# Transformer layer: gated delta-rule mixer, short convolution and Winograd-style feed-forward block

A Trainium2 kernel in Tile, and a series of changes to it. Each change is traced through the code, then its result is given.

The kernel walks the 17 token tiles in five groups; for each group 28 projection blocks run as hi/lo `F32R` matmul triples into `psd` banks, and `finish_block` evacuates each block and may return a `later`. The loop files every `later`, and `plan` files its stages, in `events`, keyed by step `3 * slot + s`, so the order in which work is traced follows those step numbers. `o_tile` then applies the output projection and norms per tile and stores `x2d` and `hTd` in DRAM. The feed-forward part reads `hTd` back by group, forms seven block combinations for a seven-product multiplication, and the down projection sums the products in `acc` tiles before `finish` normalises, adds `x2d` and stores `y`. Semaphores come from the traced reads and writes; slots come from the pools' tags and `bufs`, and `issue_after` adds some extra order on single engines.

## The inputs

The reference program's inputs, by name, type and shape:

~~~text
x_prompt: float32 [1, 2048, 1024]
x_sample: float32 [8, 16, 1024]
cache_gdn_conv: float32 [1, 8, 3, 1536]
state_gdn: float32 [1, 8, 4, 128, 128]
cache_sc_conv: float32 [1, 8, 2, 512]
norm_mix_pre: float32 [1, 1024]
w_in: float32 [1, 1024, 3592]
conv_qkv_w: float32 [1, 4, 1536]
a_log: float32 [1, 4]
dt_bias: float32 [1, 4]
gdn_norm_w: float32 [1, 128]
conv_sc_w: float32 [1, 3, 512]
w_o: float32 [1, 1024, 1024]
norm_mix_post: float32 [1, 1024]
norm_ffn_pre: float32 [1, 1024]
w_gate: float32 [1, 1024, 2816]
w_up: float32 [1, 1024, 2816]
w_down: float32 [1, 2816, 1024]
norm_ffn_post: float32 [1, 1024]
~~~

## The kernel

This version passes the check below. Parts that the changes do not touch are left out, as marked.

~~~python
from contextlib import ExitStack
import numpy as np
import concourse.bass as bass
import concourse.tile as tile
from concourse import mybir
from concourse._compat import with_exitstack
F32 = mybir.dt.float32
F32R = mybir.dt.float32r
BF16 = mybir.dt.bfloat16
AF = mybir.ActivationFunctionType
ALU = mybir.AluOpType
PSUM = bass.MemoryType.PSUM
DRAM = bass.MemoryType.DRAM
P = 128
D = 1024
KD = D // P
H = 4
DFF = 2816
NF = DFF // P
NT = 17
SAMPLE = 16
NS = 8
LS = 16
EPS = 1e-6
NEG = -1.0e30
GROUPS = [[0, 1, 2], [3, 4, 5, 6], [7, 8, 9, 10], [11, 12, 16], [13, 14, 15]]
PLACE = {t: (gi, i) for gi, g in enumerate(GROUPS) for i, t in enumerate(g)}
MAXT = max(len(g) for g in GROUPS)
W1 = MAXT * P
WF = max(W1, 2 * P + NS * (LS + 3))
RAWG = -1
AX = mybir.AxisListType
BLOCKS = [(kind, h) for kind in "kvqz" for h in range(H)] + [(kind, b) for b in range(4) for kind in "CHB"]
SEQS = ([0, 12, 1, 13, 2, 14, 3, 15, 8, 16, 9, 17, 10, 18, 11, 19, 4, 20, 5, 21, 6, 7, *range(22, 28)],
        [*range(0, 4), *range(8, 12), *range(12, 16), *range(4, 8), *range(16, 28)])
PLAN = {0: (13, 18, 20, 26, 34, 35, 39, 53, (64, 67, 69, 71), 73),
        3: (6, 12, 15, 22, 17, 27, 31, 47, (51, 54, 57, 59), 61),
        4: (6, 12, 15, 20, 17, 24, 29, 42, (45, 48, 50, 52), 55)}
TLS = True
O_SPLIT = 8
NPD, NPT, NPG = 3, 2, 2
NR, NKV, NACC = 3, 2, 3
XKB = 4
NHX = 2
NWB = 12
NDA = 6
NDR = 4
NWE = 4
NSP = 2
NDQ = 12
NDW = 21
FGROUPS = [list(range(0, 6)), list(range(6, 12)), list(range(12, 17))]
FPLACE = {t: (gi, i) for gi, g in enumerate(FGROUPS) for i, t in enumerate(g)}
FCHUNKS = [range(0, 4), range(4, 8), range(8, 12), range(12, 16), range(16, 22)]
FCH = {f: (ch, kk) for ch, c in enumerate(FCHUNKS) for kk, f in enumerate(c)}
CONSTS = {"ident": (0, 128), "ones": (128, 256), "tri_p": (256, 384), "tri_s": (384, 512),
          "blk_s": (512, 640), "smask": (640, 648), "neg_p": (648, 776), "neg_s": (776, 904)}
NCONST = 1416
# ... lines 59 to 102 left out
):
    nc = tc.nc
    V, A, G, T = nc.vector, nc.scalar, nc.gpsimd, nc.tensor
    const = ctx.enter_context(tc.tile_pool(name="const", bufs=1))
    dram = ctx.enter_context(tc.tile_pool(name="dram", bufs=1, space=DRAM))
    mixo = [dram.tile([P, H, P], F32, name=f"mixo{t}") for t in range(NT)]
    mixs = [dram.tile([P, 4, len(g) * P], F32, name=f"mixs{gi}") for gi, g in enumerate(GROUPS)]
    wsplit = [dram.tile([P, 2, KD, P], F32, name=f"wsplit{j}") for j in range(28)]
    hTd = [dram.tile([P, KD, len(g) * P], F32, name=f"hTd{gi}") for gi, g in enumerate(FGROUPS)]
    partd = [[dram.tile([len(g) // 2, P, 7, len(c) // 2, P], F32, name=f"partd{gi}_{ch}") for ch, c in enumerate(FCHUNKS)]
             for gi, g in enumerate(FGROUPS)]
    lastd = [dram.tile([P, 2, len(c) // 2, P], F32, name=f"lastd{ch}") for ch, c in enumerate(FCHUNKS)]
    fsplit = [dram.tile([P, 7, 2, 512], F32, name=f"fsplit{f}") for f in range(NF)]
    x2d = [dram.tile([P, D], F32, name=f"x2d{t}") for t in range(NT)]
    cst = const.tile([P, 904], F32, name="cst")
# ... lines 118 to 121 left out
    vec = const.tile([P, 17], F32, name="vec")
# ... lines 123 to 126 left out
    neghalf = const.tile([P, 4 * MAXT], F32, name="neghalf")
    V.memset(neghalf, -0.5)
    half = const.tile([P, 4 * MAXT], F32, name="half")
    V.memset(half, 0.5)
    def rstd(small, ss, n, scale, eps, tag):
        m = small.tile([P, n], F32, tag=tag[0] + "m", name=tag + "m")
        V.tensor_scalar(out=m, in0=ss, scalar1=scale, scalar2=eps, op0=ALU.mult, op1=ALU.add)
        r = small.tile([P, n], F32, tag=tag + "r", name=tag + "r")
        G.tensor_tensor(out=r, in0=m, in1=neghalf[:, :n], op=ALU.pow)
        return r
    def mm3(ps, pairs):
        n = len(pairs)
        for i, (l, r) in enumerate(pairs):
            T.matmul(ps, l, r, start=(i == 0), stop=(i == n - 1))
    ps_o, ps_a = ExitStack(), ExitStack()
    ps_p = ctx.enter_context(ExitStack())
    with ExitStack() as ph:
        psd = ps_p.enter_context(tc.tile_pool(name="psd", bufs=NPD, space=PSUM))
        pst = ps_p.enter_context(tc.tile_pool(name="pst", bufs=NPT, space=PSUM))
        gp = ph.enter_context(tc.tile_pool(name="gdn", bufs=1))
        wk = ph.enter_context(tc.tile_pool(name="wk", bufs=1))
        small = ph.enter_context(tc.tile_pool(name="small", bufs=2))
        def obank():
            return pso.tile([P, 512], F32, tag="o", name="obank")
        def tbank():
            return pst.tile([P, 512], F32, tag="t", name="tbank")
        def bank():
            return psg.tile([P, 512], F32, tag="g", name="gbank")
        S_init = gp.tile([P, H, P], F32, tag="S", name="S_init", bufs=2)
        V.memset(S_init, 0.0)
        now = {"S": S_init}
        junko = gp.tile([P, P], BF16, name="junko")
        U = gp.tile([P, MAXT, H, P], F32, name="U")
        AU = gp.tile([P, MAXT, H, P], F32, name="AU")
# ... lines 161 to 163 left out
        psg = inner.enter_context(tc.tile_pool(name="psg", bufs=NPG, space=PSUM))
        pso = inner.enter_context(tc.tile_pool(name="pso", bufs=8 - NPD - NPT - NPG, space=PSUM))
        hp = inner.enter_context(tc.tile_pool(name="hp", bufs=KD + NHX))
        wp = inner.enter_context(tc.tile_pool(name="wp", bufs=2))
        cp = inner.enter_context(tc.tile_pool(name="cp", bufs=2))
        h4 = lambda a: a.rearrange("p (h d) -> p h d", h=H)
        sl = lambda a: a.rearrange("p (s l) -> p s l", s=NS)
        def bc(a):
            return a.unsqueeze(2).broadcast_to([P, H, P])
        def xbuf():
            return cp.tile([P, W1], F32, tag="xk", name="xk", bufs=XKB)
        def spread(r, n):
# ... lines 176 to 181 left out
            rb = small.tile([P, W1], F32, tag="rb", name="rb")
            A.copy(rb[:, :c], ps[:, :c])
            return rb
        def split(xk, k, c, hi, lo):
            h = hp.tile([P, W1], F32R, tag="hi", name="hi")
            l = hp.tile([P, W1], F32R, tag="lo", name="lo")
            mark["hi"] = A.activation(h[:, :c], xk[:, :c], AF.Copy, scale=g_pre[:, k:k + 1])
            V.scalar_tensor_tensor(l[:, :c], xk[:, :c], g_pre[:, k:k + 1],
                                   h[:, :c].bitcast(F32), op0=ALU.mult, op1=ALU.subtract)
            hi.append(h)
            lo.append(l)
        def x_rows_load(tiles, i, nx):
            if not i:
                nx["ss"] = small.tile([P, 2 * MAXT], F32, tag="xss", name="xss")
            nx["xt"] = []
            for q in range(2):
                xt = cp.tile([P, W1], F32, tag="x", name="xt")
# ... lines 199 to 201 left out
        def x_rows(i, nx):
            for q, xt in enumerate(nx["xt"]):
                acc = nx["ss"][:, q * MAXT + i:q * MAXT + i + 1]
                with tc.issue_after(mark["A"].ins):
                    A.activation(xt, xt, AF.Square, accum_out=acc)
        def x_spread(tiles, nx):
            n = len(tiles)
            ss = nx["ss"]
            V.tensor_add(ss[:, :n], ss[:, :n], ss[:, MAXT:MAXT + n])
            nx["rb"] = spread(rstd(small, ss[:, :n], n, 1.0 / D, EPS, "x"), n)
            nx["hi"], nx["lo"], nx["xk"] = [], [], []
        def x_load(tiles, k, nx):
            c, (gi, _) = len(tiles) * P, PLACE[tiles[0]]
            xk = xbuf() if k < KD - 2 else cp.tile([P, W1], F32, tag="x", name="xt")
            o = sum(len(g) for g in GROUPS[:gi]) * P
            with tc.issue_after(wloads[-1].ins):
                nc.sync.dma_start(out=xk[:, :c], in_=xT[k, :, o:o + c])
            nx["xk"].append(xk)
        def x_norm(tiles, k, nx):
            c, xk = len(tiles) * P, nx["xk"][k]
            with tc.issue_after(mark["V"].ins):
                V.tensor_mul(xk[:, :c], xk[:, :c], nx["rb"][:, :c])
        def x_split(tiles, k, nx):
            split(nx["xk"][k], k, len(tiles) * P, nx["hi"], nx["lo"])
        wloads = []
        stores = []
        def weights(j, gi):
            w2 = wp.tile([P, 2, KD, P], F32R, tag="w2", name="w2", bufs=3)
# ... lines 230 to 236 left out
            wr = wp.tile([P, KD, P], F32, tag="wr", name="wr", bufs=2)
# ... lines 238 to 251 left out
        def fetch():
            if order:
                j, gi = order.pop(0)
                pending.append((j, *weights(j, gi)))
        def matmuls(ps, w, hi, lo, c, ks):
            wh, wl = w
            for k in ks:
                for l, r in ((wh, hi), (wh, lo), (wl, hi)):
                    T.matmul(ps[:, :c], l[:, k, :], r[k][:, :c], start=(k == 0 and r is hi and l is wh), stop=(k == KD - 1 and l is wl))
        def taps(acc, raw, w, n):
            for d in range(n - 1):
                r = V.scalar_tensor_tensor(acc, raw(d), w[:, d:d + 1], acc, op0=ALU.mult, op1=ALU.add)
            return r
        def evacuate(out, src, rb, a, b):
            if rb is None:
                A.copy(out, src)
            else:
                V.tensor_mul(out, src, rb[:, a:b] if len(out.shape) == 2 else sl(rb[:, a:b]))
        def segments(flat, pc, o, n):
            return flat[:, pc + o:pc + o + NS * n].rearrange("p (s x) -> p s x", s=NS)
        def conv_qkv(tiles, ci, ps, dst, rb):
# ... lines 273 to 276 left out
            acc = cp.tile([P, WF], F32, tag="acc", name="acc", bufs=NACC)
            R = cp.tile([P, 3 + WF], F32, tag="R", name="R", bufs=NR)
# ... lines 279 to 296 left out
        def turned(src, n):
            ps = tbank()
            for i in range(n):
                T.transpose(ps[:, i * P:(i + 1) * P], src[:, i * P:(i + 1) * P], ident)
            return ps, ps[:, :n * P].rearrange("p (t d) -> p t d", d=P)
        def sumsq(ps, n, ss, h):
            sq = cp.tile([P, W1], F32, tag="cs", name="sq")
            A.activation(sq[:, :n * P], ps[:, :n * P], AF.Square)
            V.tensor_reduce(out=ss[:, :4 * n].rearrange("p (t h) -> p h t", h=H)[:, h], in_=sq[:, :n * P].rearrange("p (t d) -> p t d", d=P),
                            axis=AX.X, op=ALU.add)
        def sm(nm, w=4 * MAXT):
            return small.tile([P, w], F32, tag=nm, name=nm)
        def finish_block(j, ps, g):
# ... lines 310 to 313 left out
            if kind == "k":
                o = gp.tile([P, W1], F32, tag="kT", name="kT", bufs=H)
                conv_qkv(tiles, 4 + h, ps, o, rb)
                g["kT"].append(o)
                def later():
                    tb, t3 = turned(o, n)
                    sumsq(tb, n, g["ssk"], h)
                    A.copy(g["kt"][:, h, :n], t3)
                return later
            if kind == "q":
                o = gp.tile([P, W1], F32, tag="qT", name="qT", bufs=H)
                conv_qkv(tiles, h, ps, o, rb)
                g["qT"].append(o)
                def later():
                    tb, _ = turned(o, n)
                    sumsq(tb, n, g["ssq"], h)
                return later
            if kind == "v":
                raw = cp.tile([P, W1], F32, tag="vraw", name="vraw", bufs=NKV)
                conv_qkv(tiles, 8 + h, ps, raw, rb)
                def later():
                    _, t3 = turned(raw, n)
                    for i in range(n):
                        A.activation(g["vt"][:, h, i], t3[:, i], AF.Copy, scale=g["rt"][:, 4 * i + h:4 * i + h + 1])
# ... lines 338 to 346 left out
            if kind == "C":
                g["cs"] = cs = cp.tile([P, W1], F32, tag="cs", name="cs")
# ... lines 349 to 352 left out
            if kind == "H":
                cs = g["cs"]
                g["acc"] = acc = cp.tile([P, WF], F32, tag="acc", name="acc", bufs=NACC)
                u = cp.tile([P, 3 + WF], F32, tag="R", name="u", bufs=NR)
# ... lines 357 to 368 left out
            if kind == "B":
                acc = g["acc"]
                last = h == 3 and g["gi"] + 1 == len(GROUPS)
                yo = wk.tile([P, W1], F32, tag="ye", name="yo") if last else cp.tile([P, W1], F32, tag="cs", name="yo")
# ... lines 373 to 381 left out
        def gate_matmuls(hi, lo, n):
            ps = bank()
            mm3(ps[:16, :n * P], [(wba[:, k, :], v[k][:, :n * P]) for k in range(KD) for v in (hi, lo)])
            return ps
        def gate_products(g, ps=None):
            n, c = g["n"], g["n"] * P
            ps = ps or gate_matmuls(g["hi"], g["lo"], n)
# ... lines 389 to 451 left out
        def gate_decay(g):
# ... lines 453 to 456 left out
            rw = small.tile([4 * MAXT, P], F32, tag="rw", name="rw", bufs=1)
            V.tensor_scalar_mul(rw[:m], ps[:m, :P], -1.0)
            grow = dram.tile([4 * MAXT, P], F32, name=f"grow{g['gi']}")
            nc.scalar.dma_start(out=grow[:m], in_=rw[:m])
            g["dt"] = dt = gp.tile([P, MAXT, H, P], F32, tag="dt", name="dt")
            nc.sync.dma_start(out=dt[:, :n].rearrange("p t h c -> p (t h) c"), in_=grow[:m].partition_broadcast(P))
        def decay_mask(g):
            dt, nG = g["dt"], g["nG"]
            with tc.issue_after(mark["V"].ins):
                for i, t in enumerate(g["tiles"]):
                    for h in range(H):
                        V.scalar_tensor_tensor(dt[:, i, h, :], dt[:, i, h, :], nG[:, 4 * i + h:4 * i + h + 1],
                                               neg_s if t == SAMPLE else neg_p, op0=ALU.add, op1=ALU.add)
            A.activation(dt[:, :g["n"]], dt[:, :g["n"]], AF.Exp)
        def decay_scale(g, i):
            dt = g["dt"][:, i]
            V.tensor_mul(dt, dt, bc(g["c2"][:, 4 * i:4 * i + 4]))
# ... lines 474 to 482 left out
        def pair_keys(g, i):
            c = slice(i * P, (i + 1) * P)
            ps = bank()
            for h in range(H):
                T.matmul(ps[:, h * P:(h + 1) * P], g["kT"][h][:, c], g["kT"][h][:, c], start=True, stop=True)
            V.tensor_mul(AU[:, i], h4(ps), g["dt"][:, i])
        def pair_queries(g, i):
            c = slice(i * P, (i + 1) * P)
            ps = bank()
            for h in range(H):
                T.matmul(ps[:, h * P:(h + 1) * P], g["kT"][h][:, c], g["qT"][h][:, c], start=True, stop=True)
            V.tensor_mul(g["dt"][:, i], h4(ps), g["dt"][:, i])
        def solve_load(g):
            n = g["n"]
            As, Ts = (wk.tile([P, NS * (P + LS)], F32, tag=nm, name=nm) for nm in ("As", "Ts"))
            Ts = Ts[:, :512]
            nc.sync.dma_start(out=Ts, in_=half_eye)
            pk = wk.tile([P, H, P], F32, tag="kl", name="pk").rearrange("p h c -> p (h c)").rearrange("p (i x) -> p i x", i=32)
# ... lines 501 to 510 left out
        def solve(g, js):
            As, Ts = g["As"], g["Ts"]
            for j in js:
                pr = wk.tile([P, 256], F32, tag="pr", name="pr")
# ... lines 515 to 519 left out
        def solve_store(g):
            utd = wk.tile([P, NS * (P + LS)], F32, tag="As", name="utd")
            ud, td = (utd[:, 512 * q:512 * q + 512].rearrange("p (x c) -> p x c", c=32) for q in range(2))
            V.transpose(td.rearrange("p x (k e) -> p k e x", e=2), g["Ts"].rearrange("p i c -> p c i"))
            V.transpose(ud, td)
            g.update(ud=ud.rearrange("p (t h) c -> p t h c", h=H), td=td.rearrange("p (t h) c -> p t h c", h=H))
        def level_a(g):
# ... lines 527 to 537 left out
            xs = wk.tile([P, NS * (P + LS)], F32, tag="Ts", name="xs")[:, :1024].rearrange("p (t h c) -> p t h c", t=MAXT, h=H)
# ... lines 539 to 561 left out
        LO, HI = slice(0, 64), slice(64, 128)
        def halves(npr):
            return [(a, min(2, npr - a)) for a in range(0, npr, 2)]
        def level_c(g):
            xs = wk.tile([P, NS * (P + LS)], F32, tag="Ts", name="xs")[:, :1024].rearrange("p (t h c) -> p t h c", t=MAXT, h=H)
# ... lines 567 to 583 left out
        def out_norm(g, i, o):
            sso = small.tile([P, H], F32, tag="sso", name="sso")
            for h in range(H):
                A.activation(junko, o[:, h, :], AF.Square, accum_out=sso[:, h:h + 1])
            e = small.tile([P, H], F32, tag="sqe", name="sqe")
# ... lines 589 to 593 left out
        def out_turn(g, i, o):
# ... lines 595 to 597 left out
            ot = wk.tile([P, H, P], F32, tag="ot", name="ot")
# ... lines 599 to 603 left out
        def tail_keys(g, i):
            kl = wk.tile([P, H, P], F32, tag="kl", name="kl")
            for h in range(H):
                A.activation(kl[:, h], g["kt"][:, h, i], AF.Copy, scale=g["tl"][:, 4 * i + h:4 * i + h + 1])
            return kl
        def chunk(g, i):
            c = slice(i * P, (i + 1) * P)
            S = now["S"]
# ... lines 612 to 614 left out
            r = wk.tile([P, H, P], F32, tag="r", name="r")
# ... lines 616 to 622 left out
            o = wk.tile([P, H, P], F32, tag="o", name="o", bufs=2)
# ... lines 624 to 630 left out
            yt = wk.tile([P, H, P], F32, tag="yt", name="yt")
# ... lines 632 to 636 left out
            Sn = gp.tile([P, H, P], F32, tag="S", name="S", bufs=2)
# ... lines 638 to 650 left out
        def sample_start(g, i):
            kz, qz = (wk.tile([P, NS * (P + LS)], F32, tag=tg, name=nm).rearrange("p (s x) -> p s x", s=NS)
# ... lines 653 to 657 left out
            smp.update(kz=kz, qz=qz, kl=kl, neG=g["neG"][:, 4 * i:4 * i + 4], r=g["vt"][:, :, MAXT - 1], yt=[q[:, W1 - P:] for q in g["qT"]],
                       o=g["sz"][:, :, W1 - P:], ye=[g["dt"][:, MAXT - 1],
                                                     wk.tile([P, H, P], F32, tag="ye", name="ye")])
        def sample_head(g, i, h):
            c = slice(i * P, (i + 1) * P)
            st = wk.tile([P, NS, P], F32, tag="st", name="st", bufs=2)
# ... lines 664 to 696 left out
        def new_group(gi, hi, lo, rb):
            tiles = GROUPS[gi]
            g = dict(gi=gi, tiles=tiles, n=len(tiles), npr=sum(t != SAMPLE for t in tiles), hi=hi, lo=lo, rb=rb,
                     kT=[], qT=[], dt=[], ssk=sm("ssk"), ssq=sm("ssq"),
                     kt=gp.tile([P, H, MAXT, P], F32, tag="kt", name="kt"),
                     vt=gp.tile([P, H, MAXT, P], F32, tag="vt", name="vt"),
                     sz=gp.tile([P, H, W1], F32, tag="sz", name="sz"))
            return g
        def plan(g, nx, events):
            gi, n, npr = g["gi"], g["n"], g["npr"]
            def at(t, f, *a):
                events.setdefault(t, []).append(lambda: f(*a))
            def thread(ts, gen):
                for t in ts:
                    at(t, next, gen, None)
# ... lines 712 to 755 left out
            else:
                at(64, ahead, g)
        def ahead(g):
            kt, vt, sz = (g[nm][:, :, MAXT - 1] if nm != "sz" else g[nm][:, :, W1 - P:] for nm in ("kt", "vt", "sz"))
            early_w[:] = [(U[:, MAXT - 1], AU[:, MAXT - 1]), (g["dt"][:, MAXT - 1], kt)]
# ... lines 761 to 767 left out
        def next_rows(gi, nx):
            tiles = GROUPS[gi]
            for k in range(NHX, KD):
                x_split(tiles, k, nx)
# ... lines 772 to 777 left out
        firsts = [psd.tile([P, 512], F32, tag="d", name="dbank") for _ in range(NPD)]
# ... lines 779 to 811 left out
        cw = gp.tile([P, 12, 4], F32, name="cw")
        scw = gp.tile([P, 4, 3], F32, name="scw")
        nc.scalar.dma_start(out=cw, in_=conv_w)
        nc.scalar.dma_start(out=scw, in_=sc_w)
        cch = gp.tile([P, 12, NS, 3], F32, name="cch")
        sch = gp.tile([P, 4, NS, 2], F32, name="sch")
        nc.scalar.dma_start(out=cch, in_=cache_c)
        nc.scalar.dma_start(out=sch, in_=cache_s)
        hist = gp.tile([P, 12, 3], F32, name="hist")
        shist = gp.tile([P, 4, 2], F32, name="shist")
        G.memset(hist, 0.0)
        G.memset(shist, 0.0)
        al = gp.tile([P, 4], F32, name="al")
        nega = gp.tile([P, 4], F32, name="nega")
# ... lines 826 to 828 left out
        gsct = gp.tile([16, 1], F32, name="gsct")
        nc.scalar.dma_start(out=gsct, in_=gsc)
        gbia = gp.tile([16, 1], F32, name="gbia")
        V.memset(gbia, 0.0)
        nc.scalar.dma_start(out=gbia[4:8, :], in_=gates[1].unsqueeze(1))
        wba_r = gp.tile([P, KD, 8], F32, name="wba_r")
        nc.scalar.dma_start(out=wba_r, in_=w_ba)
        inputs.close()
        wba = gp.tile([P, KD, 16], F32R, name="wba")
# ... lines 838 to 841 left out
        rb2 = small.tile([P, W1], F32, tag="rb2", name="rb2", bufs=1)
# ... lines 843 to 845 left out
        for gi, tiles in enumerate(GROUPS):
            g = new_group(gi, hi, lo, rb)
            if gi == 0:
                g["rb2"] = rb2
            nx = {} if gi + 1 < len(GROUPS) else None
            plan(g, nx, events)
            c = len(tiles) * P
            for slot, j in enumerate(SEQS[gi > 0]):
                jj, *w = pending.pop(0)
                assert jj == j
                early = gi == 0 and slot < NPD
                ps = firsts[slot] if early else psd.tile([P, 512], F32, tag="d", name="dbank")
                for s, ks in enumerate((range(0, 3), range(3, 6), range(6, 8))):
                    if not early:
                        matmuls(ps, w, hi, lo, c, ks)
                    if s == 2:
                        later = finish_block(j, ps, g)
                        if later:
                            wait = 10 - n if gi else 7 if BLOCKS[j][0] == "v" else 13
                            events.setdefault(3 * slot + wait, []).insert(0, later)
                        fetch()
                        if gi == 0 and slot == 0:
                            gate_products(g, gps)
                    for f in events.pop(3 * slot + s, ()):
                        f()
            if nx is not None:
                next_rows(gi + 1, nx)
                hi, lo, rb = nx["hi"], nx["lo"], None
            events = {t - 3 * len(BLOCKS): f for t, f in events.items()}
            if SAMPLE in tiles:
                nc.scalar.dma_start(out=conv_s, in_=cch)
# ... lines 877 to 885 left out
        op = ps_o.enter_context(tc.tile_pool(name="op", bufs=1, reuse_waits="tile", side="right"))
        oa = ps_a.enter_context(tc.tile_pool(name="oa", bufs=1, reuse_waits="tile", side="right"))
        pft = ps_p.enter_context(tc.tile_pool(name="pft", bufs=3, space=PSUM, reuse_waits="tile"))
        gpost = op.tile([P, D], F32, name="gpost")
        ojunk = op.tile([P, 512], BF16, name="ojunk")
        spare = [op.tile([P, D], F32, tag="hx", name="hx"), op.tile([P, KD, P], F32, tag="ht", name="ht"),
                 oa.tile([P, KD, P], F32, tag="mr", name="mr")]
        wo = {k: [oa.tile([P, D], F32R, name=f"{nm}{k}") for nm in ("woh", "wol")] for k in reversed(range(KD))}
        woh, wol = ([wo[k][q] for k in range(KD)] for q in range(2))
        ready_m = []
        def mix_split(v):
            mh = oa.tile([P, KD // 2, P], F32R, tag="mh", name="mh", bufs=3)
            ml = oa.tile([P, KD // 2, P], F32R, tag="ml", name="ml", bufs=3)
            A.copy(mh, v)
            V.tensor_sub(ml, v, mh.bitcast(F32))
            return mh, ml
        for k in range(KD):
            wh, wl = wo[k]
# ... lines 904 to 908 left out
            else:
                wr = op.tile([P, D], F32, tag="xo", name="wor", bufs=2)
# ... lines 911 to 913 left out
            if k < 2:
                ready_m.append(mix_split(early_m[k]))
        for a, b in last_stores:
            nc.sync.dma_start(out=a, in_=b)
        nc.sync.dma_start(out=gpost, in_=rows_[0].partition_broadcast(P))
        def o_load(t):
            mr = None
            if t:
                m = oa.tile([P, KD, P], F32, tag="mr", name="mr") if t > 1 else spare[2]
                mr = m[:, 0:4], m[:, 4:8]
                nc.sync.dma_start(out=mr[0], in_=mixo[t])
                gi, i = PLACE[t]
                nc.sync.dma_start(out=mr[1], in_=mixs[gi][:, :, i * P:(i + 1) * P])
            xt = op.tile([P, D], F32, tag="xo", name="xo", bufs=2)
            nc.sync.dma_start(out=xt, in_=x[t])
            return mr, xt
        ahead = []
        def o_tile(t):
            mr, xt = ahead.pop() if ahead else o_load(t)
            pss = [psd.tile([P, 512], F32, tag="d", name="dbank"), tbank()]
            for kh in range(2):
                mh, ml = mix_split(mr[kh]) if t else ready_m[kh]
                for j in range(4):
                    k = 4 * kh + j
                    for ci, (m_, w_) in enumerate(((mh, woh), (mh, wol), (ml, woh))):
                        for n in range(2):
                            T.matmul(pss[n], m_[:, j, :], w_[k][:, n * 512:(n + 1) * 512],
                                     start=(k == 0 and ci == 0), stop=(k == KD - 1 and ci == 2))
            ss = op.tile([P, 4], F32, tag="oss", name="oss", bufs=2)
            for n in range(2):
                A.activation(ojunk, pss[n], AF.Square, accum_out=ss[:, n:n + 1])
            V.tensor_add(ss[:, 0:1], ss[:, 0:1], ss[:, 1:2])
            r = rstd(op, ss[:, 0:1], 1, 1.0 / D, EPS, "ox")
            for n in range(2):
                c = slice(n * 512, (n + 1) * 512)
                V.scalar_tensor_tensor(pss[n], pss[n], r, gpost[:, c], op0=ALU.mult, op1=ALU.mult)
                V.tensor_add(xt[:, c], xt[:, c], pss[n])
            nc.scalar.dma_start(out=x2d[t], in_=xt)
            for n in range(2):
                A.activation(ojunk, xt[:, n * 512:(n + 1) * 512], AF.Square, accum_out=ss[:, 2 + n:3 + n])
            V.tensor_add(ss[:, 2:3], ss[:, 2:3], ss[:, 3:4])
            r = rstd(op, ss[:, 2:3], 1, 1.0 / D, EPS, "oy")
            hx = op.tile([P, D], F32, tag="hx", name="hx") if t else spare[0]
            V.tensor_scalar_mul(hx, xt, r)
            ht = op.tile([P, KD, P], F32, tag="ht", name="ht") if t else spare[1]
            for n in range(2):
                ps = pft.tile([P, 512], F32, tag="t", name="ftbank")
                for q in range(4):
                    k = 4 * n + q
                    T.transpose(ps[:, q * P:(q + 1) * P], hx[:, k * P:(k + 1) * P], ident)
                V.tensor_mul(ht[:, 4 * n:4 * n + 4, :], ps.rearrange("p (k c) -> p k c", k=4),
                             g_ffn[:, 4 * n:4 * n + 4].unsqueeze(2).broadcast_to([P, 4, P]))
            gi, i = FPLACE[t]
            nc.scalar.dma_start(out=hTd[gi][:, :, i * P:(i + 1) * P], in_=ht)
        for t in range(O_SPLIT):
            o_tile(t)
        ahead.append(o_load(O_SPLIT))
    nbank = [0]
    def fbank():
        i = nbank[0] % 8
        nbank[0] += 1
        pool, tag = (psd, "d") if i < NPD else (pst, "t") if i < NPD + NPT else (pft, "t")
        return pool.tile([P, 512], F32, tag=tag, name="fbank")
    dring, dprep, cast, wl = {}, [], [], []
    def down_chunk(ch):
        c = len(FCHUNKS[ch]) // 2
        def load(q):
            r = []
            for f in (FCHUNKS[ch][2 * q], FCHUNKS[ch][2 * q + 1]):
                t = dr.tile([P, D], F32, tag="dr", name="dr", bufs=4)
                with tc.issue_after(wl[0].ins) if not dring else ExitStack():
                    nc.sync.dma_start(out=t, in_=w_dn[f])
                r += [t[:, :512], t[:, 512:]]
            return r
        def part(i, q):
            b11, b12, b21, b22 = raw[q]
            if i == 1:
                V.tensor_sub(b11, b12, b11)
            elif i == 2:
                V.tensor_sub(b12, b22, b12)
            elif i == 3:
                V.tensor_sub(b11, b22, b11)
            elif i == 5:
                V.tensor_sub(b11, b11, b21)
            v = (b11, b11, b12, b11, b21, b11, b22)[i]
            n = len(dring)
            m = n % NDW
            pool, b = (dr, NDR) if m < NDR else (da, NDQ) if m < NDR + NDQ else (dn, NDW - NDR - NDQ)
            w = pool.tile([P, 2, 512], F32R, tag="dw", name="dw", bufs=b)
            with tc.issue_after(cast[0].ins) if cast else ExitStack():
                A.copy(w[:, 0], v)
            e = V if n % 3 == 2 else G
            e.tensor_tensor(out=w[:, 1], in0=v, in1=w[:, 0].bitcast(F32), op=ALU.subtract)
            dring[ch, i, q] = w
        raw = {}
        for lo in range(0, c, 2):
            qs = range(lo, min(lo + 2, c))
            for q in qs:
                raw[q] = load(q)
                yield
            for i in range(7):
                for q in qs:
                    part(i, q)
                    yield
    def prep_step(n):
        for _ in range(n):
            if dprep:
                try:
                    next(dprep[0])
                except StopIteration:
                    dprep.pop(0)
    dorder = range(len(FCHUNKS))
    late = ctx.enter_context(ExitStack())
    KH = KD // 2
    PARTS = ("B11", "T3", "T1", "T2", "B21", "T4", "B22")
    HW = max(len(g) for g in FGROUPS) * P // 2
    with ExitStack() as ph:
        fp = ph.enter_context(tc.tile_pool(name="fp", bufs=1, reuse_waits="tile"))
        def ffn_load(gi, fs):
            hw = len(FGROUPS[gi]) * P // 2
            for k in range(KD):
                h = fs.tile([P, 2 * HW], F32, tag="h", name="fh", bufs=KD)
                nc.sync.dma_start(out=h[:, :2 * hw], in_=hTd[gi][:, k, :])
                yield h
        def blocks(gi, hs, k):
            hw = len(FGROUPS[gi]) * P // 2
            return hs[k][:, :hw], hs[k][:, hw:2 * hw], hs[KH + k][:, :hw], hs[KH + k][:, hw:2 * hw]
        def ffn_sums(gi, hs, fs):
            hw = len(FGROUPS[gi]) * P // 2
            t3, t2 = [], []
            for k in range(KH):
                b11, b12, b21, b22 = blocks(gi, hs, k)
                t3.append(fs.tile([P, HW], F32, tag="t3", name="ft3", bufs=KH)[:, :hw])
                V.tensor_sub(t3[k], b22, b12)
                V.tensor_sub(b12, b12, b11)
                if gi:
                    t2.append(fs.tile([P, HW], F32, tag="t2", name="ft2", bufs=KH)[:, :hw])
                    V.tensor_sub(t2[k], b22, b12)
                else:
                    t2.append(b12)
            return t3, t2
        def ffn_prep(gi, hs, sums):
            hw = len(FGROUPS[gi]) * P // 2
            t3, t2 = sums
            X = {nm: ([], []) for nm in PARTS}
            for nm in PARTS:
                for k in range(KH):
                    b11, b12, b21, b22 = blocks(gi, hs, k)
                    if nm == "T2" and not gi:
                        V.tensor_sub(b12, b22, b12)
                    elif nm == "T4":
                        V.tensor_sub(t2[k], b21, t2[k])
                    v = {"B11": b11, "B21": b21, "B22": b22, "T3": t3[k], "T1": b12}.get(nm, t2[k])
                    h = fp.tile([P, HW], F32R, tag=f"xh{nm}{k}", name="xh")
                    l = fp.tile([P, HW], F32R, tag=f"xl{nm}{k}", name="xl")
                    A.copy(h[:, :hw], v)
                    (G if k == 0 and not gi else V).tensor_tensor(
                        out=l[:, :hw], in0=v, in1=h[:, :hw].bitcast(F32), op=ALU.subtract)
                    X[nm][0].append(h)
                    X[nm][1].append(l)
                yield X
        with tc.tile_pool(name="fs", bufs=1, reuse_waits="tile") as fs:
            hs = list(ffn_load(0, fs))
            prep = ffn_prep(0, hs, ffn_sums(0, hs, fs))
            for t in range(O_SPLIT, O_SPLIT + len(PARTS)):
                hid = next(prep)
                o_tile(t)
        fe = ph.enter_context(tc.tile_pool(name="fe", bufs=1, reuse_waits="tile"))
        nw = [0]
        def wpair():
            pool, b = (fe, NWE) if nw[0] % NWB < NWE else (fb, NWB - NWE)
            nw[0] += 1
            return pool.tile([P, 2, 512], F32R, tag="w", name="fw", bufs=b)
        def gu_weights(gi, f):
            pool = fb if (gi * NF + f) % 2 else fe
            rg = pool.tile([P, D], F32, tag="rg", name="rg")
            ru = pool.tile([P, D], F32, tag="ru", name="ru")
# ... lines 1091 to 1099 left out
            else:
                nc.sync.dma_start(out=rg, in_=w_gu[f, 0].rearrange("p k c -> p (k c)"))
                wl[:] = [nc.sync.dma_start(out=ru, in_=w_gu[f, 1].rearrange("p k c -> p (k c)"))]
                s = [fe.tile([P, 512], F32, tag=nm, name=nm) for nm in ("sA", "sB", "sC", "sD")]
# ... lines 1104 to 1119 left out
        def ffetch(n=7):
            if n == 7 and not forder:
                return
            if not fpend or len(fpend[-1][2]) == 7:
                gi, f = forder.pop(0)
                fpend.append((gi, f, [], gu_weights(gi, f)))
            for _ in range(n):
                fpend[-1][2].append(next(fpend[-1][3]))
# ... lines 1128 to 1149 left out
        fb = ph.enter_context(tc.tile_pool(name="fb", bufs=1, reuse_waits="tile"))
        ps_o.close()
        side = ExitStack()
        fd = side.enter_context(tc.tile_pool(name="fd", bufs=1, reuse_waits="tile", side="right"))
        ffetch(7 - NWE)
        def gate_up(gi, f, X, banks):
# ... lines 1156 to 1158 left out
            def ct(nm):
                return fb.tile([P, HW], F32, tag=nm, name=nm)[:, :hw]
# ... lines 1161 to 1182 left out
            if kk % 2 == 0:
                a11 = fb.tile([P, HW], F32, tag="a11", name="a11", bufs=2)
                a21 = fb.tile([P, HW], F32, tag="a21", name="a21", bufs=2)
                held[gi] = a11, a21
                v1, v2 = a11[:, :hw], a21[:, :hw]
            else:
                a11, a21 = held[gi]
                pt = fb.tile([P, 6, HW], F32, tag="pt", name="pt")
# ... lines 1191 to 1208 left out
        for gi in range(len(FGROUPS)):
# ... lines 1210 to 1213 left out
            for f in range(NF):
# ... lines 1215 to 1221 left out
                elif f == 10:
                    side.close()
                    dr = late.enter_context(tc.tile_pool(name="dr", bufs=1, reuse_waits="tile", side="right"))
                    c = len(FCHUNKS[0]) // 2
                    a = dr.tile([P, 2, c * P], F32, name="ar0")
                    with tc.issue_after(wl[0].ins):
                        nc.sync.dma_start(out=a, in_=partd[0][0][0, :, 0:2].rearrange("p i q c -> p i (q c)"))
                    first_parts = [dr.tile([P, 2, c * P], F32R, name=f"as0{i}") for i in range(2)]
# ... lines 1230 to 1236 left out
    with ExitStack() as ph:
        da = ph.enter_context(tc.tile_pool(name="da", bufs=1, reuse_waits="tile"))
        dn = ph.enter_context(tc.tile_pool(name="dn", bufs=1, reuse_waits="tile"))
        MC = max(len(c) for c in FCHUNKS)
        def acc_add(dst, ps, eng=V):
            if eng is V:
                V.tensor_add(dst, dst, ps)
            else:
                G.tensor_tensor(out=dst, in0=dst, in1=ps, op=ALU.add)
        def rows(u):
            gi, j = u
            g, hw = FGROUPS[gi][0] * P, len(FGROUPS[gi]) * P // 2
            n = P if j < len(FGROUPS[gi]) // 2 else 64
            return [(g + j * P, n), (g + hw + j * P, n)]
        yr = y.rearrange("t p d -> (t p) d")
        def load_x2(xt, p0, r0, n):
            while n:
                t, o = divmod(r0, P)
                m = min(n, P - o)
                nc.sync.dma_start(out=xt[p0:p0 + m], in_=x2d[t][o:o + m])
                p0, r0, n = p0 + m, r0 + m, n - m
        def split(v, e, first=False):
            n = v.shape[-1]
            a = da.tile([P, 2, MC * P // 2], F32R, tag="as", name="as", bufs=NDA)
            ins = A.copy(a[:, 0, :n], v)
            if first:
                cast[:] = [ins]
            e.tensor_tensor(out=a[:, 1, :n], in0=v, in1=a[:, 0, :n].bitcast(F32), op=ALU.subtract)
            return a
        def load_parts(src, lo, hi):
            n = src.shape[-2] * P
            a = da.tile([P, 4, MC * P // 2], F32, tag="ar", name="ar", bufs=3)
            nc.sync.dma_start(out=a[:, :hi - lo, :n], in_=src[:, lo:hi].rearrange("p i q c -> p i (q c)"))
            return [a[:, i, :n] for i in range(hi - lo)]
        def product(ps, ch, a, i, start):
            c = len(FCHUNKS[ch]) // 2
            while (ch, i, c - 1) not in dring:
                prep_step(1)
            for q in range(c):
                w = dring[ch, i, q]
                for ci, (x_, y_) in enumerate(((0, 0), (0, 1), (1, 0))):
                    T.matmul(ps, a[:, x_, q * P:(q + 1) * P], w[:, y_], start=(start and q == 0 and ci == 0),
                             stop=(q == c - 1 and ci == 2), skip_group_check=True)
        def finish(v, places, tail=False, hold=False):
            xt = dr.tile([P, D], F32, tag="dr", name="xr", bufs=4)
            for p0, (r0, n) in places:
                load_x2(xt, p0, r0, n)
            ss = dn.tile([P, 2], F32, tag="ss2", name="fss2", bufs=2)
            for h in range(2):
                A.activation(junk, v[:, h], AF.Square, accum_out=ss[:, h:h + 1])
            V.tensor_add(ss[:, 0:1], ss[:, 0:1], ss[:, 1:2])
            r = rstd(dn, ss[:, 0:1], 1, 1.0 / D, EPS, "f3" if tail else "f2")
            for h in range(2):
                ins = V.tensor_mul(v[:, h], v[:, h], gpo[:, 512 * h:512 * h + 512])
            def rest(h, ins=None):
                c = slice(512 * h, 512 * h + 512)
                with tc.issue_after(ins.ins) if ins else ExitStack():
                    ins = V.scalar_tensor_tensor(xt[:, c], v[:, h], r, xt[:, c], op0=ALU.mult, op1=ALU.add)
                for p0, (r0, n) in places:
                    (nc.sync if h else nc.scalar).dma_start(out=yr[r0:r0 + n, c], in_=xt[p0:p0 + n, c])
                return ins
            if hold:
                held_rows.append(rest)
                return
            for h in range(2):
                if tail:
                    held_rows[0](h, ins)
                ins = rest(h)
        def evac(dst, ps, ch):
            if ch == 0:
                A.copy(dst, ps)
            else:
                acc_add(dst, ps)
        def down_pair(ch, u, last):
# ... lines 1311 to 1316 left out
            if u not in acc:
                acc[u] = dn.tile([P, 4, 512], F32, name=f"acc{gi}_{j}")
            a1, a3, a2, a4 = (acc[u][:, i] for i in range(4))
            b1, b2, b3, b4 = (fbank() for _ in range(4))
            for i, (b, mid, dst) in enumerate(((b1, True, a4), (b2, True, a4), (b3, True, a4), (b4, True, a4),
                                               (b1, False, a1), (b2, False, a2), (b3, False, a3))):
                product(b, ch, ready[i] if i < len(ready) else split(parts[i], V if i in ((0,) if end else (0, 3)) else G, bool(ready)), i, mid)
                if dst is a4 and i:
                    acc_add(a4, b)
                else:
                    evac(dst, b, ch)
                if last:
                    prep_step(c)
            cast.clear()
            if end:
                V.tensor_sub(a2, a4, a2)
                V.tensor_sub(a3, a4, a3)
                r1, r2 = rows(u)
                finish(acc[u][:, 0:2], [(0, r1)])
                finish(acc[u][:, 2:4], [(0, r2)], hold=last)
        def down_single(ch, u):
            src = lastd[ch]
            a1, a2 = load_parts(src, 0, 2)
            if u not in acc:
                acc[u] = dn.tile([P, 2, 512], F32, name="accs")
            c1, c2 = acc[u][:, 0], acc[u][:, 1]
            b1, b2 = fbank(), fbank()
            a1, a2 = split(a1, V), split(a2, V)
            product(b1, ch, a1, 0, True)
            product(b2, ch, a1, 1, True)
            evac(c2, b1, ch)
            product(b1, ch, a2, 4, False)
            product(b2, ch, a2, 6, False)
            end = ch == len(FCHUNKS) - 1
            with tc.high_priority() if end else ExitStack():
                evac(c1, b1, ch)
                acc_add(c2, b2)
            if end:
                r1, r2 = rows(u)
                finish(acc[u], [(0, r1), (64, r2)], True)
        pairs = [(gi, j) for gi, g in enumerate(FGROUPS) for j in range(len(g) // 2)]
        single = (len(FGROUPS) - 1, len(FGROUPS[-1]) // 2)
        acc, held_rows = {}, []
        for ch, chunk in enumerate(FCHUNKS):
            end = ch == len(FCHUNKS) - 1
            if ch == 1:
                gpo = dn.tile([P, D], F32, name="gpo")
                nc.sync.dma_start(out=gpo, in_=rows_[1].partition_broadcast(P))
                junk = dn.tile([P, 512], BF16, name="junkd")
            spare = 0 if end else NDW - 7 * (len(chunk) // 2) + 2
            for k, u in enumerate(pairs):
                down_pair(ch, u, k == len(pairs) - 1)
                if k == 0 and not end:
                    down_single(ch, single)
                elif 2 <= k <= 6:
                    prep_step(spare * (k - 1) // 5 - spare * (k - 2) // 5)
            if end:
                down_single(ch, single)
def pack(i):
    f = {k: np.asarray(v) for k, v in i.items()}
    a = {}
    a["x"] = np.concatenate([f["x_prompt"].reshape(16, P, D), f["x_sample"].reshape(1, P, D)])
    xt = a["x"].reshape(NT * P, D).T.reshape(KD, P, NT * P)
    a["xT"] = np.concatenate([xt[:, :, t * P:(t + 1) * P] for g in GROUPS for t in g], axis=2)
    a["xs0"] = a["xT"][:, :, :len(GROUPS[0]) * P]
    w = f["w_in"][0]
# ... lines 1383 to 1405 left out
_OUTS = [("y", (NT, P, D)), ("conv_p", (P, 12, 3)), ("sc_p", (P, 4, 2)), ("state_p", (P, H, P)),
         ("conv_s", (P, 12, NS, 3)), ("sc_s", (P, 4, NS, 2)), ("state_s", (NS, H, P, P))]
def kernel(**inputs):
# ... lines 1409 to 1412 left out
    for name, a in pack(inputs).items():
        arrays[f"in_{name}"] = a
        args.append(nc.dram_tensor(f"in_{name}", a.shape, mybir.dt.from_np(a.dtype), kind="ExternalInput").ap())
    for name, shape in _OUTS:
        args.append(nc.dram_tensor(f"out_{name}", shape, F32, kind="ExternalOutput").ap())
# ... lines 1418 to 1432 left out
~~~

## The check

Each version is built for the chip and then run in the instruction-level simulator with its race detector on. The run must end, and the outputs must be finite and agree with the reference within bounds. A version can fail by a data race (a PSUM bank conflict among them), a semaphore race, a deadlock, NaN or inf, wrong values, a read of memory that it has not written, or a refusal by the build. The simulator fills memory that was never written with NaN and refuses most reads of bytes that still belong to an earlier tile. Tile gives a tile its slot at its first write; tiles of one tag take their slots in the order in which the code first writes them, while other ready work may be reordered; a deadlock over slots is found when the kernel is built.

## Change 1, to the kernel above

~~~diff
--- before.py
+++ after.py
@@ -1285,7 +1285,7 @@
             for h in range(2):
                 A.activation(junk, v[:, h], AF.Square, accum_out=ss[:, h:h + 1])
             V.tensor_add(ss[:, 0:1], ss[:, 0:1], ss[:, 1:2])
-            r = rstd(dn, ss[:, 0:1], 1, 1.0 / D, EPS, "f3" if tail else "f2")
+            r = rstd(dn, ss[:, 0:1], 1, 1.0 / D, EPS, "f2")
             for h in range(2):
                 ins = V.tensor_mul(v[:, h], v[:, h], gpo[:, 512 * h:512 * h + 512])
             def rest(h, ins=None):
~~~

The change gives the `rstd` call in `finish` the tag "f2" for every row set, where the tail call used "f3". Two things are to be checked: whether the one `f2r` slot in `dn` can be released by the held `rest` before the tail's `rstd` first writes it, and whether the `issue_after` edges between `held_rows[0]` and `rest` form no cycle with that release.

In the last chunk the last pair calls `finish(acc[u][:, 2:4], [(0, r2)], hold=last)` with `hold` true. Its `rstd` writes an `r` of tag `f2r`. Pool `dn` has `bufs=1` and `rstd` passes no `bufs`, so that is the tag's one slot. Its readers are the two `V.scalar_tensor_tensor` of `rest`, which is only appended to `held_rows`. `down_single` then calls `finish` with `tail` true, and its `rstd` now asks for `f2r` as well. The slot comes back only after both held halves, which are traced behind this `rstd`.

At h = 0 the held half goes behind `ins`, the tail's last `V.tensor_mul`, which reads no `r`; it can run. Then `ins = rest(h)` makes `ins` the tail's own half 0, and at h = 1 `held_rows[0](h, ins)` puts held half 1 behind it.

The circle closes: the tail's `r` waits for the one slot, the slot waits for held half 1, held half 1 waits for tail half 0, and tail half 0 reads the tail's `r`. One slot is held, a second is needed, and nothing else can free it.

Verdict: it deadlocks.

Result: the version deadlocked.

~~~text
DeadlockException: Deadlock detected!
Tile f2r_24900 (needed by I-24901, InstTensorTensor from kernel.py::135) is waiting for a slot of tag 'f2r' (without tag= or offset=, a tile's tag is its name) of pool 'dn' (bufs=1); all of that tag's slots are held by f2r_24838.
If the tiles on a line above must be live at the same time, raise bufs= for their tag or give some of them another tag.
  line 1418, in kernel: with tile.TileContext(nc, schedule_with_timeline_sim=TLS) as tc:
~~~

## Change 2, to the kernel above

This one passes the check and is taken as given; a later change starts from it.

~~~diff
--- before.py
+++ after.py
@@ -33,8 +33,8 @@
 BLOCKS = [(kind, h) for kind in "kvqz" for h in range(H)] + [(kind, b) for b in range(4) for kind in "CHB"]
 SEQS = ([0, 12, 1, 13, 2, 14, 3, 15, 8, 16, 9, 17, 10, 18, 11, 19, 4, 20, 5, 21, 6, 7, *range(22, 28)],
         [*range(0, 4), *range(8, 12), *range(12, 16), *range(4, 8), *range(16, 28)])
-PLAN = {0: (13, 18, 20, 26, 34, 35, 39, 53, (64, 67, 69, 71), 73),
-        3: (6, 12, 15, 22, 17, 27, 31, 47, (51, 54, 57, 59), 61),
+PLAN = {0: (13, 18, 20, 26, 30, 32, 36, 50, (53, 56, 58, 60), 70),
+        3: (6, 12, 15, 22, 17, 27, 31, 47, (51, 54, 56, 58), 61),
         4: (6, 12, 15, 20, 17, 24, 29, 42, (45, 48, 50, 52), 55)}
 TLS = True
 O_SPLIT = 8
@@ -861,7 +861,7 @@
                     if s == 2:
                         later = finish_block(j, ps, g)
                         if later:
-                            wait = 10 - n if gi else 7 if BLOCKS[j][0] == "v" else 13
+                            wait = 6 if gi else 7 if BLOCKS[j][0] == "v" else 10
                             events.setdefault(3 * slot + wait, []).insert(0, later)
                         fetch()
                         if gi == 0 and slot == 0:
@@ -916,8 +916,7 @@
         for a, b in last_stores:
             nc.sync.dma_start(out=a, in_=b)
         nc.sync.dma_start(out=gpost, in_=rows_[0].partition_broadcast(P))
-        def o_load(t):
-            mr = None
+        def o_tile(t):
             if t:
                 m = oa.tile([P, KD, P], F32, tag="mr", name="mr") if t > 1 else spare[2]
                 mr = m[:, 0:4], m[:, 4:8]
@@ -926,10 +925,6 @@
                 nc.sync.dma_start(out=mr[1], in_=mixs[gi][:, :, i * P:(i + 1) * P])
             xt = op.tile([P, D], F32, tag="xo", name="xo", bufs=2)
             nc.sync.dma_start(out=xt, in_=x[t])
-            return mr, xt
-        ahead = []
-        def o_tile(t):
-            mr, xt = ahead.pop() if ahead else o_load(t)
             pss = [psd.tile([P, 512], F32, tag="d", name="dbank"), tbank()]
             for kh in range(2):
                 mh, ml = mix_split(mr[kh]) if t else ready_m[kh]
@@ -967,7 +962,6 @@
             nc.scalar.dma_start(out=hTd[gi][:, :, i * P:(i + 1) * P], in_=ht)
         for t in range(O_SPLIT):
             o_tile(t)
-        ahead.append(o_load(O_SPLIT))
     nbank = [0]
     def fbank():
         i = nbank[0] % 8
@@ -1277,31 +1271,25 @@
                 for ci, (x_, y_) in enumerate(((0, 0), (0, 1), (1, 0))):
                     T.matmul(ps, a[:, x_, q * P:(q + 1) * P], w[:, y_], start=(start and q == 0 and ci == 0),
                              stop=(q == c - 1 and ci == 2), skip_group_check=True)
-        def finish(v, places, tail=False, hold=False):
+        def finish(v, places, tail=False):
             xt = dr.tile([P, D], F32, tag="dr", name="xr", bufs=4)
             for p0, (r0, n) in places:
                 load_x2(xt, p0, r0, n)
             ss = dn.tile([P, 2], F32, tag="ss2", name="fss2", bufs=2)
             for h in range(2):
-                A.activation(junk, v[:, h], AF.Square, accum_out=ss[:, h:h + 1])
+                if h and tail:
+                    V.scalar_tensor_tensor(junk, v[:, h], 1.0, v[:, h], op0=ALU.mult, op1=ALU.mult, accum_out=ss[:, h:h + 1])
+                else:
+                    A.activation(junk, v[:, h], AF.Square, accum_out=ss[:, h:h + 1])
             V.tensor_add(ss[:, 0:1], ss[:, 0:1], ss[:, 1:2])
-            r = rstd(dn, ss[:, 0:1], 1, 1.0 / D, EPS, "f3" if tail else "f2")
+            r = rstd(dn, ss[:, 0:1], 1, 1.0 / D, EPS, "f2")
             for h in range(2):
-                ins = V.tensor_mul(v[:, h], v[:, h], gpo[:, 512 * h:512 * h + 512])
-            def rest(h, ins=None):
+                V.tensor_mul(v[:, h], v[:, h], gpo[:, 512 * h:512 * h + 512])
+            for h in range(2):
                 c = slice(512 * h, 512 * h + 512)
-                with tc.issue_after(ins.ins) if ins else ExitStack():
-                    ins = V.scalar_tensor_tensor(xt[:, c], v[:, h], r, xt[:, c], op0=ALU.mult, op1=ALU.add)
+                V.scalar_tensor_tensor(xt[:, c], v[:, h], r, xt[:, c], op0=ALU.mult, op1=ALU.add)
                 for p0, (r0, n) in places:
                     (nc.sync if h else nc.scalar).dma_start(out=yr[r0:r0 + n, c], in_=xt[p0:p0 + n, c])
-                return ins
-            if hold:
-                held_rows.append(rest)
-                return
-            for h in range(2):
-                if tail:
-                    held_rows[0](h, ins)
-                ins = rest(h)
         def evac(dst, ps, ch):
             if ch == 0:
                 A.copy(dst, ps)
@@ -1333,7 +1321,7 @@
                 V.tensor_sub(a3, a4, a3)
                 r1, r2 = rows(u)
                 finish(acc[u][:, 0:2], [(0, r1)])
-                finish(acc[u][:, 2:4], [(0, r2)], hold=last)
+                finish(acc[u][:, 2:4], [(0, r2)])
         def down_single(ch, u):
             src = lastd[ch]
             a1, a2 = load_parts(src, 0, 2)
@@ -1356,7 +1344,7 @@
                 finish(acc[u], [(0, r1), (64, r2)], True)
         pairs = [(gi, j) for gi, g in enumerate(FGROUPS) for j in range(len(g) // 2)]
         single = (len(FGROUPS) - 1, len(FGROUPS[-1]) // 2)
-        acc, held_rows = {}, []
+        acc = {}
         for ch, chunk in enumerate(FCHUNKS):
             end = ch == len(FCHUNKS) - 1
             if ch == 1:
~~~

## Change 3, to the kernel above

~~~diff
--- before.py
+++ after.py
@@ -1059,11 +1059,16 @@
             for nm in PARTS:
                 for k in range(KH):
                     b11, b12, b21, b22 = blocks(gi, hs, k)
-                    if nm == "T2" and not gi:
+                    if nm == "T3" and not sums:
+                        t3.append(fs.tile([P, HW], F32, tag="t3", name="ft3", bufs=KH)[:, :hw])
+                        V.tensor_sub(t3[k], b22, b12)
+                    elif nm == "T1" and not sums:
+                        V.tensor_sub(b12, b12, b11)
+                    elif nm == "T2" and not sums:
                         V.tensor_sub(b12, b22, b12)
                     elif nm == "T4":
                         V.tensor_sub(t2[k], b21, t2[k])
-                    v = {"B11": b11, "B21": b21, "B22": b22, "T3": t3[k], "T1": b12}.get(nm, t2[k])
+                    v = t3[k] if nm == "T3" else {"B11": b11, "B21": b21, "B22": b22, "T1": b12}.get(nm, t2[k])
                     h = fp.tile([P, HW], F32R, tag=f"xh{nm}{k}", name="xh")
                     l = fp.tile([P, HW], F32R, tag=f"xl{nm}{k}", name="xl")
                     A.copy(h[:, :hw], v)
~~~

The change lets `ffn_prep` form T3, T1 and T2 itself when `sums` is empty, and makes the T2 subtraction depend on `sums` rather than on `gi`. Two things are to be checked: whether `b12` holds `b22` minus T1 when group 0's T2 is copied to `xh` and `xl`, and whether `t3` and `t2` are filled before they are indexed on every path.

For group 0 the call is `ffn_prep(0, hs, ffn_sums(0, hs, fs))`. `ffn_sums` runs `V.tensor_sub(b12, b12, b11)`, which leaves T1 in `b12`, and with `gi` equal to 0 it only does `t2.append(b12)`. The subtraction that turns T1 into T2 was left to the branch `nm == "T2" and not gi`. That branch now reads `nm == "T2" and not sums`. `sums` is the tuple `(t3, t2)`, two lists, which is true, so the branch is skipped.

`b12` therefore still holds T1 when part "T2" is copied. `xhT2` and `xlT2` receive `b12 - b11` instead of `b22` minus that. Two parts later `V.tensor_sub(t2[k], b21, t2[k])` builds T4 from the same tile and gives `b21` minus T1. Two of the seven operands are wrong for all four `k`, over all 384 of their columns in group 0, whose tiles 0 to 5 are prompt rows.

As to indexing, `ffn_sums` fills `t3` and `t2` with `KH` = 4 entries each before `t3, t2 = sums`, so no index fails here. Nothing is unwritten or out of order; the `y` rows of tiles 0 to 5 simply come out with wrong values.

Verdict: it gives wrong values.

Result: the version gave wrong values.

~~~text
output 0 (1, 2048, 1024): relative error 6.955e-01 (under 2e-2 is asked for); farthest at (0, 344, 112): -19.32651138305664 for 14.84362506866455
output 1 (8, 16, 1024): relative error 2.719e-06 (under 2e-2 is asked for); farthest at (7, 2, 640): 2.6526505947113037 for 2.6525204181671143
output 2 (1, 1, 3, 1536): relative error 3.239e-07 (under 2e-2 is asked for); farthest at (0, 0, 2, 600): 1.3072584867477417 for 1.3072600364685059
output 3 (1, 1, 4, 128, 128): relative error 4.392e-06 (under 2e-2 is asked for); farthest at (0, 0, 3, 10, 106): 0.055784910917282104 for 0.05579478666186333
output 4 (1, 1, 2, 512): relative error 5.008e-07 (under 2e-2 is asked for); farthest at (0, 0, 1, 47): 1.323166847229004 for 1.3231645822525024
[cut]
~~~

## Change 4, on top of change 2

~~~diff
--- before.py
+++ after.py
@@ -33,8 +33,8 @@
 BLOCKS = [(kind, h) for kind in "kvqz" for h in range(H)] + [(kind, b) for b in range(4) for kind in "CHB"]
 SEQS = ([0, 12, 1, 13, 2, 14, 3, 15, 8, 16, 9, 17, 10, 18, 11, 19, 4, 20, 5, 21, 6, 7, *range(22, 28)],
         [*range(0, 4), *range(8, 12), *range(12, 16), *range(4, 8), *range(16, 28)])
-PLAN = {0: (13, 18, 20, 26, 30, 32, 36, 50, (53, 56, 58, 60), 70),
-        3: (6, 12, 15, 22, 17, 27, 31, 47, (51, 54, 56, 58), 61),
+PLAN = {0: (13, 18, 20, 26, 34, 35, 39, 53, (64, 67, 69, 71), 73),
+        3: (6, 12, 15, 22, 17, 27, 31, 47, (51, 54, 57, 59), 61),
         4: (6, 12, 15, 20, 17, 24, 29, 42, (45, 48, 50, 52), 55)}
 TLS = True
 O_SPLIT = 8
@@ -861,7 +861,7 @@
                     if s == 2:
                         later = finish_block(j, ps, g)
                         if later:
-                            wait = 6 if gi else 7 if BLOCKS[j][0] == "v" else 10
+                            wait = 10 - n if gi else 7 if BLOCKS[j][0] == "v" else 13
                             events.setdefault(3 * slot + wait, []).insert(0, later)
                         fetch()
                         if gi == 0 and slot == 0:
@@ -916,7 +916,8 @@
         for a, b in last_stores:
             nc.sync.dma_start(out=a, in_=b)
         nc.sync.dma_start(out=gpost, in_=rows_[0].partition_broadcast(P))
-        def o_tile(t):
+        def o_load(t):
+            mr = None
             if t:
                 m = oa.tile([P, KD, P], F32, tag="mr", name="mr") if t > 1 else spare[2]
                 mr = m[:, 0:4], m[:, 4:8]
@@ -925,6 +926,10 @@
                 nc.sync.dma_start(out=mr[1], in_=mixs[gi][:, :, i * P:(i + 1) * P])
             xt = op.tile([P, D], F32, tag="xo", name="xo", bufs=2)
             nc.sync.dma_start(out=xt, in_=x[t])
+            return mr, xt
+        ahead = []
+        def o_tile(t):
+            mr, xt = ahead.pop() if ahead else o_load(t)
             pss = [psd.tile([P, 512], F32, tag="d", name="dbank"), tbank()]
             for kh in range(2):
                 mh, ml = mix_split(mr[kh]) if t else ready_m[kh]
@@ -962,6 +967,7 @@
             nc.scalar.dma_start(out=hTd[gi][:, :, i * P:(i + 1) * P], in_=ht)
         for t in range(O_SPLIT):
             o_tile(t)
+        ahead.append(o_load(O_SPLIT))
     nbank = [0]
     def fbank():
         i = nbank[0] % 8
@@ -1271,7 +1277,7 @@
                 for ci, (x_, y_) in enumerate(((0, 0), (0, 1), (1, 0))):
                     T.matmul(ps, a[:, x_, q * P:(q + 1) * P], w[:, y_], start=(start and q == 0 and ci == 0),
                              stop=(q == c - 1 and ci == 2), skip_group_check=True)
-        def finish(v, places, tail=False):
+        def finish(v, places, tail=False, hold=False):
             xt = dr.tile([P, D], F32, tag="dr", name="xr", bufs=4)
             for p0, (r0, n) in places:
                 load_x2(xt, p0, r0, n)
@@ -1321,7 +1327,7 @@
                 V.tensor_sub(a3, a4, a3)
                 r1, r2 = rows(u)
                 finish(acc[u][:, 0:2], [(0, r1)])
-                finish(acc[u][:, 2:4], [(0, r2)])
+                finish(acc[u][:, 2:4], [(0, r2)], hold=last)
         def down_single(ch, u):
             src = lastd[ch]
             a1, a2 = load_parts(src, 0, 2)
@@ -1344,7 +1350,7 @@
                 finish(acc[u], [(0, r1), (64, r2)], True)
         pairs = [(gi, j) for gi, g in enumerate(FGROUPS) for j in range(len(g) // 2)]
         single = (len(FGROUPS) - 1, len(FGROUPS[-1]) // 2)
-        acc = {}
+        acc, held_rows = {}, []
         for ch, chunk in enumerate(FCHUNKS):
             end = ch == len(FCHUNKS) - 1
             if ch == 1:
~~~

The change restores the later `PLAN` steps, the longer waits, `o_load` with `ahead`, and the `hold` argument and `held_rows` list, leaving the body of `finish` alone. Two things are to be checked: whether `finish`, called with `hold=last`, stores the last pair's second rows to `y` exactly once, and whether the tiles loaded through `ahead` keep their `mr` and `xo` slots until `o_tile(O_SPLIT)` reads them.

In the version it starts from, `finish` goes straight from `rstd` and the two `V.tensor_mul` to a loop over h that runs `V.scalar_tensor_tensor` and stores `yr[r0:r0 + n, c]`. The diff adds only the parameter `hold` to its signature. No line of that body reads `hold`, and none touches `held_rows`. The last pair's second rows are thus stored once: columns 0 to 511 from the scalar queue, 512 to 1023 from sync. Both readers of its `f2r` tile are traced before the next `rstd`.

`ahead.append(o_load(O_SPLIT))` runs once, after `o_tile(7)` is traced. Tag `mr` has one slot, which tile 7 gives up after its two `mix_split` calls; tag `xo` has two, and tile 8 can take the one tile 6 used. `o_tile(8)` pops the entry, and `o_load(9)` runs only inside `o_tile(9)`, so neither slot is rewritten in between. `op` and `oa` are entered on `ps_o` and `ps_a`, so leaving `ph` does not end them.

The `PLAN` rows and `wait` line match the printed passing kernel: the last k `later` is at 31, before entry 34, and the last v `later` at 70, before 73.

Verdict: it passes the check.

Result: the version passed the check.

## Change 5, to the kernel above

~~~diff
--- before.py
+++ after.py
@@ -1300,7 +1300,8 @@
                 return
             for h in range(2):
                 if tail:
-                    held_rows[0](h, ins)
+                    with tc.issue_after(ins.ins):
+                        held_rows[0](h)
                 ins = rest(h)
         def evac(dst, ps, ch):
             if ch == 0:
~~~

The change calls `held_rows[0](h)` inside `tc.issue_after(ins.ins)` instead of passing `ins` for `rest` to apply around its one vector instruction. Two things are to be checked: whether the wider block adds edges only to instructions on the engine of `ins`, leaving the `yr` stores free, and whether the held and tail `scalar_tensor_tensor` instructions keep an order in which each `r` and `xt` is ready.

`held_rows[0]` is `rest`, whose signature has `ins=None`. Called as `held_rows[0](h)` it enters a plain `ExitStack()`, so its only edge comes from the block around the call. That `ins` is `V.tensor_mul` at h = 0 and the tail's own `V.scalar_tensor_tensor` at h = 1, both on VectorE. `issue_after` adds edges only from instructions traced on the engine of `ins`. Inside the block stand one `V.scalar_tensor_tensor` and one `yr` store, issued from the scalar queue at h = 0 and from sync at h = 1. Only the vector instruction gets an edge; the stores follow their data alone.

The held `r` has tag `f2r` and the tail's has `f3r`, one slot of `dn` each, so the tail's `rstd` waits for no held reader. Tag `dr` has four slots, so the tail's `xt` needs not the held one.

The edges run tail `tensor_mul`, held half 0, and tail half 0, held half 1. None leads from a held half back to the tail's `rstd` or load. Both `r` tiles and both `xt` loads are traced before their readers, so the ordinary read-after-write waits cover them, and no cycle exists.

Verdict: it passes the check.

Result: the version passed the check.

## Change 6, to the kernel above

~~~diff
--- before.py
+++ after.py
@@ -927,12 +927,15 @@
             xt = op.tile([P, D], F32, tag="xo", name="xo", bufs=2)
             nc.sync.dma_start(out=xt, in_=x[t])
             return mr, xt
-        ahead = []
+        rows_in, omark = {0: o_load(0)}, {}
         def o_tile(t):
-            mr, xt = ahead.pop() if ahead else o_load(t)
+            mr, xt = rows_in.pop(t)
+            halves_m = [mix_split(mr[kh]) if t else ready_m[kh] for kh in range(2)]
+            if t + 1 < NT:
+                rows_in[t + 1] = o_load(t + 1)
             pss = [psd.tile([P, 512], F32, tag="d", name="dbank"), tbank()]
             for kh in range(2):
-                mh, ml = mix_split(mr[kh]) if t else ready_m[kh]
+                mh, ml = halves_m[kh]
                 for j in range(4):
                     k = 4 * kh + j
                     for ci, (m_, w_) in enumerate(((mh, woh), (mh, wol), (ml, woh))):
@@ -947,10 +950,15 @@
             for n in range(2):
                 c = slice(n * 512, (n + 1) * 512)
                 V.scalar_tensor_tensor(pss[n], pss[n], r, gpost[:, c], op0=ALU.mult, op1=ALU.mult)
-                V.tensor_add(xt[:, c], xt[:, c], pss[n])
+                omark["V"] = V.tensor_add(xt[:, c], xt[:, c], pss[n])
             nc.scalar.dma_start(out=x2d[t], in_=xt)
+            if t + 1 < NT:
+                o_rows(t, xt, ss)
+            else:
+                omark["last"] = lambda: o_rows(t, xt, ss)
+        def o_rows(t, xt, ss):
             for n in range(2):
-                A.activation(ojunk, xt[:, n * 512:(n + 1) * 512], AF.Square, accum_out=ss[:, 2 + n:3 + n])
+                omark["A"] = A.activation(ojunk, xt[:, n * 512:(n + 1) * 512], AF.Square, accum_out=ss[:, 2 + n:3 + n])
             V.tensor_add(ss[:, 2:3], ss[:, 2:3], ss[:, 3:4])
             r = rstd(op, ss[:, 2:3], 1, 1.0 / D, EPS, "oy")
             hx = op.tile([P, D], F32, tag="hx", name="hx") if t else spare[0]
@@ -967,14 +975,14 @@
             nc.scalar.dma_start(out=hTd[gi][:, :, i * P:(i + 1) * P], in_=ht)
         for t in range(O_SPLIT):
             o_tile(t)
-        ahead.append(o_load(O_SPLIT))
     nbank = [0]
     def fbank():
         i = nbank[0] % 8
         nbank[0] += 1
-        pool, tag = (psd, "d") if i < NPD else (pst, "t") if i < NPD + NPT else (pft, "t")
+        pool, tag = (pft, "t") if i < 8 - NPD - NPT else (pst, "t") if i < 8 - NPD else (psd, "d")
         return pool.tile([P, 512], F32, tag=tag, name="fbank")
     dring, dprep, cast, wl = {}, [], [], []
+    SUMS = ("sA", "sB", "sC", "sD")
     def down_chunk(ch):
         c = len(FCHUNKS[ch]) // 2
         def load(q):
~~~

The change loads each `o_tile`'s rows one tile ahead, moves its second half into `o_rows`, defers the last tile's through `omark["last"]`, and reverses `fbank`'s pool order. Two things are to be checked: whether `o_rows` runs for every tile, so that all of `hTd` is written before `ffn_load` reads it, and whether the `mr`, `xo` and `mh` slots are released in the order of the new first writes.

The store `hTd[gi][:, :, i * P:(i + 1) * P]` now sits at the end of `o_rows`. `o_tile(t)` calls `o_rows` only under `if t + 1 < NT:`. `NT` is 17, so tile 16 takes the else branch, `omark["last"] = lambda: o_rows(t, xt, ss)`. The diff introduces `omark`, so every use of it stands in the added lines: it is set for "V", "A" and "last", and "last" is never called.

Tile 16 is index 4 of `FGROUPS[2]`, which is tiles 12 to 16. Its columns 512 to 639 of `hTd[2]` are therefore never stored, for any of the eight k. `ffn_load` for group 2 copies `hTd[gi][:, k, :]`, all 640 columns. One fifth of every such read is memory that was never written, which the simulator fills with NaN.

The slots hold. Both `mix_split` calls of tile t are traced before `o_load(t + 1)` rewrites the single `mr` slot; the two `xo` slots serve tiles t and t + 1; of three `mh` slots the next tile needs one freed by matmuls already traced. The reversed `fbank` keeps three, two and three banks. The missing store alone decides.

Verdict: it produces NaN or inf.

Result: the version produced NaN or inf.

~~~text
NonfiniteError: hTd2_112 has 16384 nan elements, 20%
~~~
